# A change to a kernel

A Trainium2 kernel in raw Bass. Each change is traced through the code before it is run; then its result is given, and at the end why.

## The inputs

From the reference program:

~~~python
D_MODEL = 2048
BATCH = 1
SEQ = 256
DEPTH = 1
MIX_WIDTH = D_MODEL
HGRN_HEADS = 8
HGRN_KDIM = 128
HGRN_VDIM = MIX_WIDTH // 2 // HGRN_HEADS
HGRN_CHUNK = 64
ATTN_HEADS = 8
ATTN_HEAD_DIM = MIX_WIDTH // 2 // ATTN_HEADS
IDX_HEADS = 16
IDX_DIM = 64
DSA_TOPK = 256
DSA_QBLOCK = 64
N_MEM = 256
CROSS_HEADS = 4
CROSS_HEAD_DIM = 128
CROSS_WIDTH = CROSS_HEADS * CROSS_HEAD_DIM
D_FF = 4 * D_MODEL
EPS = 1e-6
HG_K = HGRN_HEADS * HGRN_KDIM
HG_V = HGRN_HEADS * HGRN_VDIM
ATT_W = ATTN_HEADS * ATTN_HEAD_DIM
SPLIT_SIZES = (HG_K, HG_K, HG_V, HG_V, ATT_W, ATT_W, ATT_W, IDX_HEADS * IDX_DIM, IDX_DIM, IDX_HEADS)
SPLIT_POINTS = tuple(int(p) for p in np.cumsum(SPLIT_SIZES)[:-1])
IN_WIDTH = int(sum(SPLIT_SIZES))
OUT_WIDTH = HG_V + ATT_W
DEPTH_2 = 2
MEM_LEN = 256
HEAD_DIM = 128
MIX_W = D_MODEL
MEM_HEADS = 4
MEM_W = MEM_HEADS * HEAD_DIM
POOL_W = MIX_W - MEM_W
POOL_WINDOWS = (2, 4, 8, 16)
POOL_GROUPS = len(POOL_WINDOWS)
POOL_GC = POOL_W // POOL_GROUPS
def setup_inputs(seed=0):
    out = dict(first_inputs(seed))
    for name, value in second_inputs(seed + 1).items():
        if name != "x":
            out[name + "_2"] = value
    return out
def setup_inputs(seed=0):
    import zlib
    import numpy as np
    out = dict(_drawn_inputs(seed))
    spreads = {}
    factors = {'hgrn_lb_logits': 8.0,
     'hgrn_onorm': 5.572,
     'attn_qnorm': 8.0,
     'attn_knorm': 8.0,
     'norm_cross': 8.0,
     'mem_norm': 8.0,
     'xq_norm': 8.0,
     'xk_norm': 8.0,
     'norm_mlp': 3.155,
     'norm_g_2': 2.871,
     'mem_norm_g_2': 8.0,
     'a_pool_scale_2': 4.517,
     'kv_norm_g_2': 8.0,
     'cmp_pe_2': 6.907}
    for name, (base, spread) in spreads.items():
        noise = np.random.default_rng([zlib.crc32(name.encode()), seed]).standard_normal(out[name].shape)
        drawn = base * np.exp(spread * noise) if base else spread * noise
        out[name] = __import__('jax').numpy.asarray(drawn.astype(out[name].dtype))
    for name, factor in factors.items():
        out[name] = (out[name] * factor).astype(out[name].dtype)
    return out
~~~

## The kernel

This version passes the check below. Parts that the changes do not touch are left out, as marked.

~~~python
from contextlib import ExitStack
import concourse.bass as bass
from concourse import mybir
F32 = mybir.dt.float32
I32 = mybir.dt.int32
F32R = mybir.dt.float32r
ALU = mybir.AluOpType
ACT = mybir.ActivationFunctionType
AX = mybir.AxisListType.X
P = 128
D = 2048
KT = D // P
T = 256
TH = T // P
HD = 128
# ... lines 16 to 26 left out
CMP_LEN, CMP_STRIDE = 32, 16
N_CMP = (T - CMP_LEN) // CMP_STRIDE + 1
ROPE_THETA = 500000.0
ROT = HD // 4
# ... lines 31 to 39 left out
class Gemm:
    def __init__(self, b0, blocks, g0, groups, rows, width):
        self.b0, self.blocks, self.g0, self.groups, self.rows, self.width = b0, blocks, g0, groups, rows, width
# ... lines 43 to 48 left out
def plan_stream():
    order = [("hgrn_qf", 4, 4), ("hgrn_v", 2, 2), ("gate_q_k", 6, 6), ("idx_q", 2, 2), ("idx_tail", 1, 1, 4, 80),
# ... lines 51 to 55 left out
             ("cmp_kv", 2, 2), ("sel_k", 1, 1), ("sel_v", 1, 1), ("win_k", 1, 1), ("win_v", 1, 1),
             ("cmp_hid_k", 1, 1, 8, 256), ("nsa_gate", 1, 1, 4, 36), ("cmp_hid_v", 1, 1, 8, 256), ("nsa_q", 3, 3), ("nsa_zq", 3, 3), ("nsa_qm", 1, 1), ("nsa_zm", 1, 1),
# ... lines 58 to 64 left out
def build_program(nc, a):
    PLAN = plan_stream()
    ctx = ExitStack()
    with ctx:
        def sb(name, shape, dt=F32):
            return ctx.enter_context(nc.sbuf_tensor(name, shape, dt))
        def sem(name):
            return ctx.enter_context(nc.semaphore(name))
        proj_at = (nc.sbuf_base + 31) // 32 * 32
        proj = sb("proj", [P, 64, T])
        hidden = nc.alloc_sbuf_tensor_at("hidden", [P, 2, KT, T], F32R, offset=proj_at)
        hT = sb("hT", [P, KT, T])
        x_high = sb("x_high", [P, KT, T], F32R)
        x_low = sb("x_low", [P, KT, T], F32R)
        ring = sb("ring", [P, RING, CHUNK])
        w_high = sb("w_high", [P, UNITS, CHUNK // 2], F32R)
        w_low = sb("w_low", [P, UNITS, CHUNK // 2], F32R)
        scratch = sb("scratch", [P, 6144])
        heads_scratch = sb("heads_scratch", [P, 3072])
        ident = sb("ident", [P, P])
        ones = sb("ones", [P, P])
        gains = sb("gains", [P, 2, P])
        pe_cols = sb("pe_cols", [P, 2, CMP_LEN])
        lower = sb("lower", [P, 16])
        causal = sb("causal", [P, T])
        cmp_mask = sb("cmp_mask", [P, TH, 16])
        rstd = sb("rstd", [P, 2, 2 * T])
        scale_all = sb("scale_all", [P, T + 2 * TH])
        scale_rows_ = scale_all[:, 0:T]
        ikT = sb("ikT", [P, T])
        idx_w = sb("idx_w", [P, TH, 16])
# ... lines 96 to 102 stand in the diff
        kcmpT = sb("kcmpT", [P, 64])
        bank = [ctx.enter_context(nc.psum_tensor(f"bank{i}", [P, 512], F32)) for i in range(8)]
        landed = [sem(f"landed{i}") for i in range(RING)]
        units_used = sem("units_used")
        high_ready = sem("high_ready")
        low_ready = sem("low_ready")
        evacuated = sem("evacuated")
        mix_gain_in = sem("mix_gain_in")
        gains_in = sem("gains_in")
        gains_rest_in = sem("gains_rest_in")
        tokens_in = sem("tokens_in")
        tokens_rest_in = sem("tokens_rest_in")
        misc_in = sem("misc_in")
        out_stored = sem("out_stored")
        consts_ready = sem("consts_ready")
        pool_order = sem("pool_order")
        dve_order = sem("dve_order")
        act_order = sem("act_order")
        gains_turned = sem("gains_turned")
        gains_ready = sem("gains_ready")
        rows_scaled = sem("rows_scaled")
        rows_squared = sem("rows_squared")
        rows_turned = sem("rows_turned")
        rows_high = sem("rows_high")
        rows_kept = sem("rows_kept")
        norm_squares = sem("norm_squares")
        norm_folded = sem("norm_folded")
        norm_sums = sem("norm_sums")
        norm_root = sem("norm_root")
        x_ready = sem("x_ready")
        h_high = sem("h_high")
# ... lines 134 to 173 left out
        rope_angle = sem("rope_angle")
        rope_sin = sem("rope_sin")
        rope_swapped = sem("rope_swapped")
        rope_done = sem("rope_done")
# ... lines 178 to 186 left out
        cmp_ready = sem("cmp_ready")
# ... lines 188 to 200 left out
        hgrn_v = proj[:, 48:56, :].rearrange("p a t -> p (a t)").rearrange("p (h n) -> p h n", h=TH)
        attn_v = proj[:, 0:8, :].rearrange("p a t -> p (a t)").rearrange("p (h n) -> p h n", h=TH)
        def values_at(tile):
            return proj[:, tile:tile + 4, :].rearrange("p a t -> p (a t)").rearrange("p (h n) -> p h n", h=TH)
        up_flat = heads_scratch[:, 1024:2048]
        up_rows = up_flat.rearrange("p (h n) -> p h n", h=TH)
        down_rows = proj[:, 32:48, :].rearrange("p a t -> p (a t)").rearrange("p (h n) -> p h n", h=TH)
        cross_v, mem_v0, sel_v, win_v, mem_v1 = (values_at(t) for t in (12, 52, 12, 20, 60))
# ... lines 209 to 224 left out
        rope_c, rope_s = (scratch[0:ROT, c:c + T] for c in (4848, 5104))
# ... lines 226 to 239 left out
        hidT = scratch[:, 4608:4608 + 16 * N_CMP].rearrange("p (c m n) -> p c m n", c=2, m=2)
        hid_rows = heads_scratch[0:4 * N_CMP, 2048:2560].rearrange("p (c n) -> p c n", c=2)
        n_blocks = CMP_LEN * 4 * N_CMP
        def blocks(c):
            return pair_tile(24 + 16 * c, 8)[:, 0:n_blocks].rearrange("p (l n) -> p l n", l=CMP_LEN)
        ROPE_TURNS = ([(proj[0:ROT, t:t + 2, :], 2, None) for t in (8, 10, 16, 18)]
                      + [(kcmpT[0:ROT, 0:4 * N_CMP].rearrange("p (m t) -> p m t", m=4), 4, CMP_LEN - 1)]
                      + [(proj[0:ROT, t:t + 2, :], 2, None) for t in range(24, 36, 2)])
# ... lines 248 to 261 left out
        CAUSAL, FULL, CMP = (P, T), (T, T), (N_CMP + 1, N_CMP + 1)
        items = []
        for h in range(8):
            items.append(Item(proj[:, 24 + h, :], proj[:, 32 + h, :], attn_v[:, :, h * HD:h * HD + HD],
                              CAUSAL, proj[:, 24 + h, :], mask=[sel_bias[:, h_, :] for h_ in range(TH)]))
        DSA = range(0, 8)
        for h in range(4):
            items.append(Item(proj[:, 16 + h, :], proj[:, 8 + h, :], cross_v[:, :, h * HD:h * HD + HD],
                              FULL, proj[:, 28 + h, :]))
        CROSS = range(8, 12)
        for h in range(4):
            items.append(Item(proj[:, 24 + h, :], proj[:, 48 + h, :], mem_v0[:, :, h * HD:h * HD + HD],
                              FULL, proj[:, 24 + h, :]))
        MEM0 = range(12, 16)
        for h in range(12):
            kv = h // 3
            for branch in range(3):
                q = proj[:, 24 + h, :]
                gate = nsa_gates[:, :, 3 * h + branch]
                if branch == 0:
                    it = Item(q, kcmpT[:, kv * N_CMP:kv * N_CMP + N_CMP + 1], vcmp[:, kv, :], CMP, None,
                              mask=[cmp_mask[:, h_, :] for h_ in range(TH)], gate=gate, last=False)
                elif branch == 1:
                    it = Item(q, proj[:, 8 + kv, :], sel_v[:, :, kv * HD:kv * HD + HD], CAUSAL, None,
                              mask=causal_at, gate=gate, first=False, last=False)
                else:
                    it = Item(q, proj[:, 16 + kv, :], win_v[:, :, kv * HD:kv * HD + HD], CAUSAL, q,
# ... lines 289 to 291 left out
        for h in range(4):
            items.append(Item(proj[:, 48 + h, :], proj[:, 56 + h, :], mem_v1[:, :, h * HD:h * HD + HD],
                              FULL, proj[:, 48 + h, :]))
        MEM1 = range(52, 56)
        outs_before = [sum(it.last for it in items[:n]) for n in range(len(items) + 1)]
        operands, x_made = [("mix", 4), ("cross_mem", 4), ("mem0", 4), ("mix_y", 4), ("cross", 4),
                            ("mem1", 4), ("cross_y", 1), ("mlp", 4), ("pool", 4), ("pooled", 4), ("pool_y", 4), ("kv", 4),
                            ("nsa", 4), ("nsa_y", 4)], {}
        total = 0
        for name, n in operands:
            x_made[name] = total
            total += n
        def hg_tiles(hg):
            return pair_tile(2 * hg), pair_tile(8 + 2 * hg)
        def pair_tile(n, step=2):
            return proj[:, n:n + step, :].rearrange("p a t -> p (a t)")
        def units_of(*names):
            return [(name, k) for name in names for k in range(8 * PLAN[name].blocks)]
        def side_by_side(units, steps):
            return [units[len(units) * n // steps:len(units) * (n + 1) // steps] for n in range(steps)]
        GATED_FIRST = (3, 0, 1, 2)
        BESIDE_MEM0 = units_of("pool_in")[:16]
        FIRST_COLS = 512
        FIRST_LOW = 2
        LEAD = 6
        LAG = 3
        TURN_UNITS = 2
        TRAIL = 2
        LEAD_FROM = (0, 0, 0, 1, 2, 3, 4, 5, 6)
        EARLY_LEAD_FROM = tuple(range(9))
        FIRST_LEAD_FROM = (0, 1, 4, 5, 6, 7, 8, 9, 10)
        MLP_SUMS_AT = 9
        TURN_AT = 2
# ... lines 325 to 330 stand in the diff
        ROPE_NEEDED = {NSA[0]: 6, NSA[1]: len(ROPE_TURNS)}
        HEADS_NORMED = {**{DSA[2 * n]: 5 + n for n in range(4)}, CROSS[0]: 10, CROSS[2]: 12}
        SILU_STEP = 46
        HGRN_OUT_STEPS, IDX_STEPS = 6, IDX_HEADS
        HGRN_OUT_AT, HGRN_SUM_AT, HGRN_DONE_AT = ([3 * m + k for m in range(4)] for k in range(3))
        ONE_BANK_HEADS = 6
        def idx_bank(n):
            return 4 if n < ONE_BANK_HEADS else 4 + n % 2
        BESIDE_INDEX = units_of("attn_v")
        BESIDE_MIX_HEADS = units_of("cross_k", "cross_v")
        BESIDE_DSA = units_of("mem_k0", "mem_v0")
        BESIDE_CROSS = units_of("mem_k1", "mem_v1")
        CROSS_HEADS = 12
        CROSS_Y = 8
        BESIDE_CHAINS = ("gate_q_k", "idx_q", "attn_v", "cross_k", "cross_v", "mem_k0", "mem_v0", "cross_q", "mem_k1",
                         "mem_v1", "pool_zm", "nsa_zq", "nsa_qm", "nsa_zm")
        TOKENS_FIRST = ("attn_v", "cross_v", "mem_v0", "mem_v1")
        NEW_ROWS = {"cross_k": 8, "mem_k0": 16, "mem_k1": 24}
        NEW_OPERAND = {"nsa_gate": "nsa"}
        BESIDE_NSA = units_of("nsa_zq", "nsa_qm", "nsa_zm")
        @block.sync
        def _(sp):
            x_rows = a["x"].rearrange("a (h p) n -> p (a h) n", p=P)
            mem_rows = a["mem"].rearrange("a (h p) n -> p (a h) n", p=P)
            mem2_rows = a["mem_2"].rearrange("a (h p) n -> p (a h) n", p=P)
            sp.dma_start(tokens[:, :, 0:FIRST_COLS], x_rows[:, :, 0:FIRST_COLS]).then_inc(tokens_in, 16)
            def load_other_gains():
                row = 0
                for name, n, view in (("kv_norm_g_2", 16, "(r c) -> r c"), ("final_g_2", 16, "(r c) -> r c"),
                                      ("a_pool_scale_2", 12, "l (r c) -> (l r) c"), ("hgrn_lb_logits", 16, "l (r c) -> (l r) c"),
                                      ("hgrn_onorm", 1, None), ("attn_qnorm", 1, None), ("attn_knorm", 1, None),
                                      ("xq_norm", 1, None), ("xk_norm", 1, None)):
                    rows = a[name].rearrange(view, c=P) if view else a[name]
# ... lines 364 to 366 left out
            def stream(name, source):
                g = PLAN[name]
                def block_of(n, b, more):
                    for j in range(4):
                        need = 8 * b + 2 * j - 2 * RING + 2
                        if need > 0:
                            if name in FROM_RING and b == g.b0:
                                sp.wait_ge(units_used, need)
                            else:
                                sp.wait_ge(low_ready, need + more)
                        dst = ring[:, j, 0:g.rows * g.width].rearrange("p (k n) -> p k n", k=g.rows)
# ... lines 378 to 384 left out
                peel = g.blocks if g.blocks < 3 or name in ("out0", "nsa_q") else int(g.b0 == 0)
# ... lines 386 to 439 left out
            stream("sel_v", columns(w_kv, 1536))
            stream("win_k", columns(w_kv, 2048))
            stream("win_v", columns(w_kv, 2560))
# ... lines 443 to 448 left out
            stream("nsa_q", columns(w_b, 0))
            stream("nsa_zq", columns(w_b, 1572))
            stream("nsa_qm", columns(w_b, 3108))
            stream("nsa_zm", columns(w_b, 3620))
            sp.wait_ge(h_turned, 8)
            sp.wait_ge(x_ready, x_made["nsa"] + 4)
            sp.dma_start(final_gain, spread(a["final_g_2"].rearrange("(o n) -> o n", o=1), 0, P)).then_inc(final_gain_in, 16)
            stream("out1", columns(w_out2[D:2 * D, :], 0))
            out_rows = a["out"].rearrange("a (h p) n -> p (a h) n", p=P)
            for piece, h in ((0, 0), (0, 1), (1, 0)):
                cols = slice(1024 * piece, 1024 * piece + 1024)
                sp.wait_ge(final_rows[h], piece + 1)
                sp.dma_start(out_rows[:, h, cols], tokens[:, h, cols]).then_inc(out_stored, 16)
            sp.wait_ge(out_stored, 64)
        @block.gpsimd
        def _(pool):
            count = [0]
            def then(ins):
                count[0] += 1
                ins.then_inc(pool_order, 1)
                pool.wait_ge(pool_order, count[0])
            def select(out, pattern, base, per_row, op=ALU.is_ge, fill=0.0):
                then(pool.affine_select(out=out, in_=out, compare_op=op, fill=fill, base=base,
                                        pattern=pattern, channel_multiplier=per_row))
            then(pool.memset(ident[:, :], 0.0))
            select(ident[:, :], [[-1, P]], 0, 1, ALU.not_equal, 1.0)
            pool.memset(ones[:, :], 1.0)
            pool.memset(eps_col[:, 0:1], EPS)
            pool.memset(eps_col[:, 1:2], 1.5707963267948966)
            pool.memset(eps_col[:, 2:3], 0.0).then_inc(consts_ready, 1)
            then(pool.memset(causal[:, :], 0.0))
            select(causal[:, :], [[-1, T]], P, 1, fill=HIDE)
            then(pool.memset(cmp_mask[:, :, :], 0.0))
# ... lines 482 to 492 stand in the diff
                v = level_mask[:, n, :].rearrange("p (b w) -> p b w", w=w)
                select(v, [[-2 * w, CHUNK_T // w], [0, w]], 0, 1)
                select(v, [[2 * w, CHUNK_T // w], [0, w]], w - 1, -1)
            then(pool.memset(hg_reset, 1.0))
            v = hg_reset.rearrange("p (c t) -> p c t", t=CHUNK_T)
            pool.memset(v[:, :, 0], 0.0).then_inc(consts_ready, 1)
            def low_parts(name):
                g = PLAN[name]
                pieces = 4 if name in BESIDE_CHAINS else 2
                if name in HID:
                    pool.wait_ge(low_ready, 8 * g.b0)
                    pool.sem_inc(low_ready, 8)
                    return
                def block_of(b, more, more_blocks=False):
                    for u in range(8):
                        r0, rows = g.unit(u)
                        n = rows * g.width // pieces
# ... lines 510 to 515 stand in the diff
                            first = r0 * g.width + k * n
                            last = pool.tensor_tensor(w_low[:, u % UNITS, part], ring[:, u // 2, first:first + n],
                                                      w_high[:, u % UNITS, part], ALU.subtract)
                        last.then_inc(low_ready, 1)
                peel = g.blocks if g.blocks < 3 else int(g.b0 == 0)
                for n in range(peel):
                    block_of(g.b0 + n, 0)
                if peel < g.blocks:
                    with pool.Fori(0, g.blocks - peel) as i:
                        block_of(g.b0 + peel, i * 8, True)
            for name in PLAN:
                low_parts(name)
        @block.tensor
        def _(pe):
            def group_free(g, more=0):
                if g >= 2:
                    pe.wait_ge(evacuated, g - 1 + more)
            def parts(u, g):
                rows = g.unit(u)[1]
                return (w[:, u % UNITS, 0:rows * g.width].rearrange("p (k n) -> p k n", k=rows)
                        for w in (w_high, w_low))
            def accumulate(out, w, x, start, stop, tokens_first=False):
                (wh, wl), (xh, xl) = w, x
                for n, (a_, b_) in enumerate(((wh, xh), (wh, xl), (wl, xh))):
                    lhs, rhs = (b_, a_) if tokens_first else (a_, b_)
                    mm = pe.matmul(out, lhs, rhs, start=start and n == 0, stop=stop and n == 2,
                                   skip_group_check=True)
                return mm
            def features_unit(g, b, u, pair, x, first, of, more=0):
                pe.wait_ge(low_ready, 8 * b + u + 1 + more)
                wh, wl = parts(u, g)
                r0, rows = g.unit(u)
                for k in range(rows):
                    kt = first + r0 + k
                    for f in range(g.width // P):
# ... lines 551 to 555 left out
            def tokens_unit(g, b, u, pair, x, first, of, more=0):
                pe.wait_ge(low_ready, 8 * b + u + 1 + more)
                wh, wl = parts(u, g)
                r0, rows = g.unit(u)
                for k in range(rows):
                    kt = first + r0 + k
                    xh, xl = x(kt)
                    for h in range(TH):
                        t = slice(h * P, h * P + P)
                        mm = accumulate(pair[h][:, 0:g.width], (wh[:, k, :], wl[:, k, :]), (xh[:, t], xl[:, t]),
                                        start=(kt == 0), stop=(kt == of - 1), tokens_first=True)
                mm.then_inc(units_used, 1)
            def narrow_unit(g, b, u, pair, x, first, of):
                pe.wait_ge(low_ready, 8 * b + u + 1)
                wh, wl = parts(u, g)
                r0, rows = g.unit(u)
                for k in range(rows):
                    kt = first + r0 + k
                    mm = accumulate(pair[0][0:g.width, 0:T], (wh[:, k, :], wl[:, k, :]), x(kt),
# ... lines 575 to 578 left out
            def product(name, unit, x, made=None, ready=x_ready, sums=None, begun=0, sums_at=7):
                g = PLAN[name]
                def block_of(n, more, more_groups, wait):
                    group_free(g.g0 + n, more_groups)
                    for u in range(8):
# ... lines 584 to 587 left out
                        unit(g, g.b0 + n, u, pair_of(g.g0 + n), x, 4 * (u // 2), KT, more)
# ... lines 589 to 650 left out
            def turn_probs(n):
# ... lines 652 to 655 left out
                for h in range(TH):
                    for s in range(TH):
                        w = min(P, (N_CMP if it.widths == CMP else it.widths[h]) - s * P)
# ... lines 659 to 663 left out
            def weigh_values(n):
# ... lines 665 to 671 left out
                if it.widths == CMP:
                    mm = pe.matmul(o, it.v[0:N_CMP, :], pT[0:N_CMP, P:3 * P], start=it.first, stop=it.last,
# ... lines 674 to 700 left out
            def attend(which, units=(), trail=()):
                for n, beside in enumerate(side_by_side(units, len(which) + LAG + 1)):
                    for name, k in beside:
# ... lines 704 to 706 left out
                    if n < len(which) and which[n] in ROPE_NEEDED:
                        pe.wait_ge(rope_done, ROPE_NEEDED[which[n]])
# ... lines 709 to 736 left out
            def hgrn_step(s, more):
                pe.wait_ge(hg_operands, s + 1 + more)
                pe.wait_ge(hg_placed, 5 + max(s - 1, 0) + more)
# ... lines 740 to 787 left out
            def index_logits(n):
# ... lines 789 to 796 left out
                q = proj[:, 40 + n // 2, :]
# ... lines 798 to 801 left out
            for n, beside in enumerate(side_by_side(BESIDE_INDEX, HGRN_OUT_STEPS + IDX_STEPS)):
                for name, k in beside:
# ... lines 804 to 820 left out
            def heads(pairs, units):
                for first, steps in batches(pairs, units):
                    for k, beside in enumerate(steps):
                        for name, u in beside:
# ... lines 825 to 893 left out
                            norm_sum(columns=True)
                        tokens_unit(g, g.b0 + n, u, pair_of(g.g0 + n), operand, 4 * (u // 2), KT)
                        if n and u == TURN_AT:
                            turn_up(4 * part + n - 1)
                g = PLAN[f"down{part}"]
                for n in range(4):
                    group_free(g.g0 + n)
                    last = part == 3 and n == 3
                    for u in range(8):
                        if n == 0 and u % 2 == 0:
                            pe.wait_ge(hidden_ready, 4 * part + 1 + u // 2 + 1)
                        if last and u == 1:
                            add_down_rows(n, pair_of(g.g0 + n))
                        (features_unit if last else tokens_unit)(g, g.b0 + n, u, pair_of(g.g0 + n), hidden_tile,
                                                                 4 * (u // 2), KT)
                        if n == 0 and u == TURN_AT:
                            turn_up(4 * part + 3)
                        if part == 3 and n and u == TURN_AT:
                            turn_down(n - 1)
            product("pool_qm", features_unit, operand, made=x_made["pool"], sums=norm_sum)
            product("pool_zm", features_unit, operand)
            pe.wait_ge(evacuated, PLAN["pool_zm"].g0)
            attend(MEM0, BESIDE_MEM0)
            product("pool_in", features_unit, operand, begun=2)
            g = PLAN["pool_mix"]
            for u in range(8):
                j = u // 2
                if u % 2 == 0:
                    group_free(g.g0 + j)
                    pe.wait_ge(x_ready, x_made["pooled"] + j + 1)
                features_unit(g, g.b0, u, pair_of(g.g0 + j),
# ... lines 925 to 953 stand in the diff
                        one_unit(*unit)
                g = PLAN[name]
                group_free(g.g0)
                pe.wait_ge(blocks_built, c + 1)
                hid = bank[2 * (g.g0 % 2)][0:4 * N_CMP, 0:g.width]
                for u in range(8):
                    if u % 2 == 0:
                        pe.wait_ge(landed[u // 2], 16 * (g.b0 + 1))
                    for k in range(4):
                        l = 4 * u + k
                        at = (l % 8) * g.width
                        mm = pe.matmul(hid, blocks(c)[:, l, :], ring[:, u // 2, at:at + g.width], start=(l == 0),
                                       stop=(l == CMP_LEN - 1))
# ... lines 967 to 973 stand in the diff
                        mm = pe.transpose(bank[6][:, n:n + 4 * N_CMP], hid_rows[:, c, m * P:m * P + P],
                                          ident[0:4 * N_CMP, 0:4 * N_CMP])
                mm.then_inc(hid_turned, 1)
            def second_layer():
                pe.wait_ge(hid_act, 3)
                for m in range(2):
                    pe.matmul(bank[7][:, 0:4 * N_CMP], cmp_w2[:, 0, m, :], hidT[:, 0, m, :], start=(m == 0), stop=(m == 1))
                for kv in range(4):
                    for m in range(2):
                        mm = pe.matmul(bank[5][0:N_CMP, kv * P:kv * P + P],
# ... lines 984 to 995 stand in the diff
                for h in range(TH):
                    mm = pe.transpose(bank[4][:, 36 * h:36 * h + 36], gate_rows[:, h * P:h * P + P], ident[0:36, 0:36])
                mm.then_inc(gates_turned, 1)
            def turn_h(i):
                pe.wait_ge(evacuated, PLAN["out0"].g0 + 4)
                pe.wait_ge(silu_ready, 5)
                if i:
                    pe.wait_ge(h_kept, i)
                for k in range(4):
# ... lines 1005 to 1013 stand in the diff
                    beside[n]()
                if n in H_TURN_AFTER:
                    turn_h(H_TURN_AFTER.index(n))
            pe.wait_ge(h_kept, 8)
            attend(range(NSA[0], MEM1[-1] + 1), BESIDE_NSA[ROPED:-TRAIL], BESIDE_NSA[-TRAIL:])
            product("out1", tokens_unit, operand, made=x_made["nsa_y"])
        @block.scalar
        def _(act):
            count = [0]
            def then(ins):
                count[0] += 1
                ins.then_inc(act_order, 1)
                act.wait_ge(act_order, count[0])
            made = [0]
            gemm_of = {b: g for g in PLAN.values() for b in range(g.b0, g.b0 + g.blocks)}
            last_unit = 8 * len(gemm_of)
            def high_unit(g, b, u, more=0):
                r0, rows = g.unit(u)
                n = rows * g.width
                if u % 2 == 0:
                    act.wait_ge(landed[u // 2], 16 * (b + 1) + 2 * more)
                if g is PLAN["nsa_gate"] and u < UNITS:
                    act.wait_ge(units_used, PLAN["win_v"].made())
                elif g is PLAN["nsa_q"] and b == g.b0 and u < UNITS:
                    act.wait_ge(units_used, 8 * PLAN["nsa_gate"].b0 + UNITS + u + 1)
                elif 8 * b + u >= UNITS:
                    act.wait_ge(units_used, 8 * b + u + 1 - UNITS + more)
                act.activation(w_high[:, u % UNITS, 0:n], ring[:, u // 2, r0 * g.width:r0 * g.width + n], ACT.Copy)\
                   .then_inc(high_ready, 1)
            def high(count):
# ... lines 1044 to 1118 left out
            def heads(pairs, units, rows=None, late=None):
                for first, steps in batches(pairs, units):
                    batch = range(first, first + BATCH)
                    for n, beside in zip(batch, steps):
                        square_heads(n)
                        high(len(beside))
# ... lines 1125 to 1174 left out
            def keep_turned(n):
# ... lines 1176 to 1179 left out
                r = N_CMP if it.widths == CMP else P
                c = slice(P, 3 * P) if it.widths == CMP else (slice(P, 4 * P) if it.widths == CAUSAL else slice(0, 4 * P))
                act.activation(probsT[0:r, n % 2, c], bank[6][0:r, c], ACT.Copy).then_inc(turned_kept, 1)
            def attend(which, units=()):
                first, end = which[0], which[-1] + 1
                for k, beside in enumerate(side_by_side(units, len(which) + LAG + 1)):
                    n = first + k
                    high(len(beside))
# ... lines 1188 to 1246 left out
            for n, beside in enumerate(side_by_side(BESIDE_INDEX, HGRN_OUT_STEPS + IDX_STEPS)):
                high(len(beside))
# ... lines 1249 to 1312 left out
            for n, units in enumerate((1, 2, 1, 2)):
# ... lines 1314 to 1326 left out
            act.wait_ge(rope_angle, 1)
            act.activation(rope_s[:, :], rope_s[:, :], ACT.Sin).then_inc(rope_sin, 1)
            act.activation(rope_c[:, :], rope_c[:, :], ACT.Sin, scale=-1.0, bias=eps_col[0:ROT, 1:2]).then_inc(rope_sin, 1)
            high(8)
            high_parts("win_k")
            for u in range(8):
                if u < UNITS:
                    high(1)
                else:
                    act.wait_ge(units_used, 8 * PLAN["win_v"].b0 + u + 1)
                h_high_parts(0, G_2B, 2 * u, 2)
            for c, name in enumerate(HID):
# ... lines 1339 to 1344 left out
                act.activation(hid_rows[:, c, :], bank[2 * (g % 2)][0:4 * N_CMP, 0:PLAN[name].width], ACT.Silu)\
# ... lines 1346 to 1350 left out
            act.activation(hidT.rearrange("p c m n -> p (c m) n"),
                           bank[6][:, 0:256].rearrange("p (a n) -> p a n", a=4)[:, :, 0:4 * N_CMP],
# ... lines 1353 to 1358 left out
            for i, n in enumerate(H_TURN_AFTER):
# ... lines 1360 to 1407 left out
        def _(dve):
            count = [0]
            def then(ins):
                count[0] += 1
                ins.then_inc(dve_order, 1)
                dve.wait_ge(dve_order, count[0])
# ... lines 1414 to 1433 left out
            def tiles(t0):
                return lambda n, c, b: dve.tensor_copy(
                    proj[:, bass.ds(n * 4 + (t0 + 2 * c), 2), :].rearrange("p a t -> p (a t)"), b[:, :])
            def rows(v):
                return lambda n, c, b: dve.tensor_copy(v[:, c, bass.ds(n * 512, 512)], b[:, :])
            def keys(t0):
                return lambda n, c, b: dve.tensor_scalar(
                    proj[:, bass.ds(n * 4 + (t0 + 2 * c), 2), :].rearrange("p a t -> p (a t)"), b[:, :], -ATT_SCALE,
                    None, ALU.mult)
            def scaled_keys(t0):
                return lambda n, c, b: dve.scalar_tensor_tensor(
                    out=proj[:, bass.ds(n * 4 + (t0 + 2 * c), 2), :], in0=two(b), scalar=-ATT_SCALE, in1=scale_two,
                    op0=ALU.mult, op1=ALU.mult)
            def scaled_tiles(t0):
                return lambda n, c, b: dve.tensor_tensor(proj[:, bass.ds(n * 4 + (t0 + 2 * c), 2), :], two(b),
# ... lines 1449 to 1535 left out
            def operand_rows(name, cols, keep_h=False, after={}):
                for n in range(KT // 2):
# ... lines 1538 to 1551 left out
                    for work in after.get(n, ()):
                        work()
            def read_out_ended(beside, places):
                for name, u in beside:
# ... lines 1556 to 1563 left out
            def heads(pairs, units, places, between=(), late=None):
                parts = side_by_side(between, len(pairs))
                for first, steps in batches(pairs, units):
                    for k, beside in enumerate(steps):
# ... lines 1568 to 1570 left out
                        read_out_ended(beside, places)
# ... lines 1572 to 1608 left out
            def attend(which, units=(), places=None, works={}):
                first, end = which[0], which[-1] + 1
                for k, beside in enumerate(side_by_side(units, len(which) + LAG + 1)):
                    n = first + k
                    read_out_ended(beside, places)
# ... lines 1614 to 1635 left out
            def first_low(u):
                dve.wait_ge(high_ready, u + 1)
                dve.tensor_tensor(w_low[:, u, :], ring[:, 0, 1024 * u:1024 * u + 1024], w_high[:, u, :], ALU.subtract)\
                   .then_inc(low_ready, 1)
# ... lines 1640 to 1642 left out
            operand_rows("mix", G_MIX, keep_h=True, after={0: (lambda: first_low(0),), 1: (lambda: first_low(1),), 2: (other_gains,)})
# ... lines 1644 to 1651 left out
            for c in range(2):
                dve.wait_ge(hg_act, 4 + c)
                for t in range(4 * c, 4 * c + 4):
                    last = dve.tensor_scalar(proj[:, 8 + t, :], proj[:, 8 + t, :], lower[:, 8 + t:9 + t], lower[:, t:t + 1],
# ... lines 1656 to 1773 left out
            for n, beside in enumerate(side_by_side(BESIDE_INDEX, HGRN_OUT_STEPS + IDX_STEPS)):
                read_out_ended(beside, {"attn_v": scaled_rows(attn_v)})
# ... lines 1776 to 1801 left out
            operand_rows("cross_mem", G_MEM, after={3 + n: early[2 * n:2 * n + 2] for n in range(5)})
# ... lines 1803 to 1805 left out
            operand_rows("mem0", G_M2A, after={4 + n: (lambda n=n: normed_head(MIX_PAIRS[BATCH + n]),) for n in range(BATCH)})
# ... lines 1807 to 1815 left out
            operand_rows("mem1", G_M2B, after={1: (lambda: keep("cross_q", scaled_tiles(16)),)})
# ... lines 1817 to 1836 left out
            for part in range(4):
# ... lines 1838 to 1860 left out
                if part == 0:
                    keep("down0", rows(down_rows))
# ... lines 1863 to 1878 left out
            for n, win in enumerate(POOL_WINDOWS):
                then(dve.tensor_scalar(pair_tile(44 + n, 1), count_t, float(win), None, ALU.min))
# ... lines 1881 to 1885 left out
            def window(n):
                u = proj[:, 3 * n:3 * n + 3, :]
# ... lines 1888 to 1894 left out
                rc = spread(proj[:, 44 + n:45 + n, :], 1, 3)
                then(dve.tensor_tensor(src, src, rc, ALU.mult))
                then(dve.tensor_tensor(proj[:, 32 + 3 * n:35 + 3 * n, :], src, u, ALU.subtract))
# ... lines 1898 to 1910 left out
            def low_split(t, x, n):
                splits[0] += 1
                dve.wait_ge(split_high, splits[0])
                dve.tensor_tensor(flat(x_low, x, n), pair_tile(t, n), flat(x_high, x, n), ALU.subtract).then_inc(x_ready, 1)
            splits = [0]
            for n in range(4):
                low_split(32 + 3 * n, 3 * n, 3)
            pool_block(5)
            low_split(24, 12, 4)
            for j in range(4):
                g = PLAN["pool_mix"].g0 + j
                dve.wait_ge(silu_ready, 2 + (3 * j + 2) // 4)
                dve.wait_ge(units_used, PLAN["pool_mix"].made(j))
                for f in range(3):
                    t = 3 * j + f
                    last = dve.scalar_tensor_tensor(out=proj[:, 12 + t, :],
                                                    in0=bank[2 * (g % 2) + f // 2][:, (f % 2) * T:(f % 2) * T + T],
                                                    scalar=gains[:, 1, G_POOL.start + t:G_POOL.start + t + 1],
                                                    in1=proj[:, 12 + t, :], op0=ALU.mult, op1=ALU.mult)
                last.then_inc(evacuated, 1)
                if j > 1:
                    low_split(12 + 4 * (j - 2), 4 * (j - 2), 4)
            low_split(20, 8, 4)
            residual_and_operand("out0", 1, G_KV)
            def rotate(n):
                x, tiles_, t_from = ROPE_TURNS[n]
                if t_from is None:
                    c = spread(rope_c[:, :].rearrange("p (m t) -> p m t", m=1), 1, 2)
                    s = spread(rope_s[:, :].rearrange("p (m t) -> p m t", m=1), 1, 2)
                    view = lambda y: y[0:ROT, 0:2 * T].rearrange("p (m t) -> p m t", m=2)
                else:
# ... lines 1942 to 1954 stand in the diff
                col = stats[0:ROT, 0, 8:9]
                then(dve.tensor_copy(col, bank[6][0:ROT, 0:1]))
                ang, turns = rope_s[:, :], rope_c[:, :]
                then(dve.tensor_scalar(ang, bank[5][0:ROT, 0:T], col, None, ALU.mult))
                then(dve.tensor_scalar(turns, ang, 0.15915494309189535, 12582912.0, ALU.mult, ALU.add))
                then(dve.tensor_scalar(turns, turns, 12582912.0, None, ALU.subtract))
                for part in TWO_PI_PARTS:
                    then(dve.scalar_tensor_tensor(out=ang, in0=turns, scalar=-part, in1=ang, op0=ALU.mult, op1=ALU.add))
                then(dve.tensor_scalar(ang, ang, 3.1415925, -3.1415925, ALU.min, ALU.max))
                then(dve.tensor_scalar(turns, ang, -1.0, None, ALU.mult))
                dve.tensor_tensor(turns, turns, ang, ALU.max).then_inc(rope_angle, 1)
            def build_blocks(c):
                dve.wait_ge(evacuated, PLAN["cmp_kv"].g0 + c + 1)
                for kv in range(4):
                    z = proj[:, 4 * c + kv, :].rearrange("p (m r) -> p r m", r=CMP_STRIDE)
                    for half in range(2):
                        l = slice(CMP_STRIDE * half, CMP_STRIDE * half + CMP_STRIDE)
                        last = dve.tensor_tensor(blocks(c)[:, l, kv * N_CMP:kv * N_CMP + N_CMP],
                                                 z[:, :, half:half + N_CMP],
                                                 spread(pe_cols[:, c, l].rearrange("p (l n) -> p l n", n=1), 2, N_CMP),
                                                 ALU.add)
                last.then_inc(blocks_built, 1)
            def hidden_read(c):
                dve.wait_ge(hid_act, c + 1)
                dve.sem_inc(evacuated, 1)
            dve.wait_ge(misc_in, 32)
            dve.tensor_copy(rstd[0:1, 0, 0:T], pos_i[:, :]).then_inc(rope_pos, 1)
            scale_known()
            keep("cmp_kv", scaled_tiles(0))
            rope_angles()
            build_blocks(0)
            keep("sel_k", scaled_keys(8))
            build_blocks(1)
            keep("sel_v", scaled_rows(sel_v))
            dve.wait_ge(evacuated, PLAN["sel_v"].g0 + 1)
            dve.wait_ge(rope_sin, 2)
            for n in range(2):
                rotate(n)
            keep("win_k", scaled_keys(16))
            for p in range(8):
                last = h_low_parts(0, G_2B, 2 * p, 2)
# ... lines 1996 to 2001 stand in the diff
            dve.wait_ge(units_used, 8 * g.b0 + 4)
            hidden_read(0)
            dve.wait_ge(units_used, g.made())
            dve.tensor_tensor(gate_rows, bank[2 * (g.g0 % 2)][0:36, 0:T], scale_rows_[0:36, :], ALU.mult)\
               .then_inc(evacuated, 1)
            dve.wait_ge(evacuated, g.g0 + 1)
            hidden_read(1)
            dve.wait_ge(cmp_second, 1)
            dve.tensor_copy(vcmp[0:N_CMP, :, :].rearrange("p m d -> p (m d)"), bank[5][0:N_CMP, :])
            dve.tensor_scalar(kcmpT[:, 0:4 * N_CMP], bank[7][:, 0:4 * N_CMP], -ATT_SCALE, None,
                              ALU.mult).then_inc(cmp_ready, 1)
            dve.wait_ge(cmp_ready, 1)
            g, queries = PLAN["nsa_q"], scaled_tiles(24)
            for b in range(3):
                read_out(g, b, 0, lambda n, c, from_bank: queries(b, c, from_bank))
                if b == 0:
                    rotate(4)
                dve.wait_ge(evacuated, g.g0 + b + 1)
                for n in (5 + 2 * b, 6 + 2 * b):
                    rotate(n)
            dve.wait_ge(silu_ready, 5)
            places = {"nsa_zq": scaled_tiles(36), "nsa_qm": scaled_tiles(48), "nsa_zm": scaled_tiles(52)}
            def gate_y(c):
                t, z = NSA_Y[c]
                dve.wait_ge(silu_ready, 6 + c)
                dve.tensor_tensor(pair_tile(t, 4), pair_tile(t, 4), pair_tile(z, 4), ALU.mult).then_inc(y_gated, 1)
            def low_y(c):
                dve.wait_ge(y_high, c + 1)
                dve.tensor_tensor(flat(x_low, 4 * c, 4), pair_tile(NSA_Y[c][0], 4), flat(x_high, 4 * c, 4), ALU.subtract)\
                   .then_inc(x_ready, 1)
            def gate_kept(c, outs):
# ... lines 2033 to 2093 left out
~~~

## The check

Each version is built for the chip and then run in the instruction-level simulator with its race detector on. The run must end, and the outputs must be finite and agree with the reference within bounds. A version can fail by a data race, a semaphore race, a deadlock, NaN or inf, wrong values, a read of memory that it has not written, or a refusal by the build. The simulator fills memory that was never written with NaN and refuses most reads of bytes that still belong to an earlier tile. The race detector takes semaphore waits and drains, with what follows from them, as order. Queue order serves between TensorE's matmuls and transposes, except in the row-tile case below; on another engine it does not order a compute instruction's write after an earlier compute instruction's read, whatever the distance. It also counts as data races, when nothing orders them, two engines on one PSUM bank and 32-partition quadrant, reads included; two matmuls from different row tiles of one tiling mode into one bank and quadrant; and two Pool instructions in which different Q7 cores both read or both write the same 16 partitions, the cores being counted from each operand's start partition. A wait on an engine's compute instruction covers its earlier compute instructions. Most reads of SBUF or PSUM bytes last written under another tensor's name are refused, padding included.

## Change 1, to the kernel above

~~~diff
--- before.py
+++ after.py
@@ -96,7 +96,6 @@
         stats = sb("stats", [P, 2, 16])
         best = sb("best", [P, TH, 8])
         nsa_gates = sb("nsa_gates", [P, TH, 36])
-        swap = sb("swap", [ROT, ROT])
         inv_row = sb("inv_row", [1, ROT])
         eps_col = sb("eps_col", [P, 4])
         tok_rstd = sb("tok_rstd", [P, 8])
@@ -325,6 +324,7 @@
         ROPED = 2
         HID = ("cmp_hid_k", "cmp_hid_v")
         FROM_RING = ("nsa_gate", "nsa_q")
+        UNBROKEN = ("down0", "down1", "down2")
         NSA_Y = ((24, 36), (28, 40), (32, 44), (48, 52))
         H_TURN_AFTER = (11, 13, 14, 16, 18, 20, 21, 22)
         IDX_SQUARE_STEP, IDX_ROOT_STEP = 10, 14
@@ -482,11 +482,9 @@
             select(cmp_mask[:, :, :], [[P, TH], [-CMP_STRIDE, 16]], 1 - CMP_LEN, 1, fill=HIDE)
             pool.memset(cmp_mask[:, :, N_CMP], HIDE / 8)
             pool.memset(kcmpT[:, 4 * N_CMP:64], 0.0)
-            then(pool.memset(swap[:, :], 0.0))
-            select(swap[:, :], [[-1, ROT]], -ROT // 2, 1, ALU.not_equal, -1.0)
-            select(swap[:, :], [[-1, ROT]], ROT // 2, 1, ALU.not_equal, 1.0)
             for j in range(ROT):
-                last = pool.memset(inv_row[:, j:j + 1], float(ROPE_THETA ** (-(j % (ROT // 2)) * 2.0 / ROT)))
+                turn = float(ROPE_THETA ** (-(j % (ROT // 2)) * 2.0 / ROT))
+                last = pool.memset(inv_row[:, j:j + 1], -turn if j < ROT // 2 else turn)
             last.then_inc(consts_ready, 1)
             then(pool.memset(level_mask[:, :, :], 1.0))
             for n, w in enumerate(LEVELS):
@@ -510,6 +508,8 @@
                         if 8 * b + u < FIRST_LOW and g.b0 == 0 and not more_blocks:
                             pool.wait_ge(low_ready, u + 1)
                             continue
+                        if name not in UNBROKEN and 8 * b + u > 0:
+                            pool.wait_ge(low_ready, 8 * b + u + more)
                         pool.wait_ge(high_ready, 8 * b + u + 1 + more)
                         for k in range(pieces):
                             part = slice(k * n, k * n + n)
@@ -925,29 +925,14 @@
                               lambda kt: (x_high[:, 3 * j + kt, :], x_low[:, 3 * j + kt, :]), 0, 3)
             product("out0", features_unit, lambda kt: operand(4 * GATED_FIRST[kt // 4] + kt % 4), made=x_made["pool_y"])
             product("cmp_kv", features_unit, operand, made=x_made["kv"], sums=lambda: norm_sum(columns=True))
-            swaps = [0]
-            def swap_halves(x, width):
-                n = swaps[0]
-                if n >= 2:
-                    pe.wait_ge(rope_done, n - 1)
-                pe.matmul(bank[5 + n % 2][0:ROT, 0:width], swap[:, :], x, start=True, stop=True)\
-                  .then_inc(rope_swapped, 1)
-                swaps[0] += 1
             pe.wait_ge(rope_pos, 1)
             pe.matmul(bank[5][0:ROT, 0:T], ones[0:1, 0:ROT], rstd[0:1, 0, 0:T], start=True, stop=True)
             pe.matmul(bank[6][0:ROT, 0:2], inv_row[0:1, :], ones[0:1, 0:2], start=True, stop=True)\
               .then_inc(rope_pos, 1)
             product("sel_k", features_unit, operand)
             product("sel_v", tokens_unit, operand)
-            pe.wait_ge(rope_angle, 1)
-            pe.wait_ge(evacuated, PLAN["sel_v"].g0)
-            for t in (8, 10):
-                swap_halves(proj[0:ROT, t:t + 2, :], 2 * T)
             product("win_k", features_unit, operand)
             product("win_v", tokens_unit, operand)
-            pe.wait_ge(evacuated, PLAN["win_v"].g0)
-            for t in (16, 18):
-                swap_halves(proj[0:ROT, t:t + 2, :], 2 * T)
             for c, name in enumerate(HID):
                 if c:
                     for unit in units_of("nsa_gate"):
@@ -967,7 +952,7 @@
                     mm.then_inc(units_used, 1)
             def turn_hidden():
                 pe.wait_ge(hid_act, 2)
-                pe.wait_ge(rope_done, 4)
+                pe.wait_ge(rope_angle, 1)
                 for c in range(2):
                     for m in range(2):
                         n = 64 * (2 * c + m)
@@ -984,12 +969,6 @@
                                        hidT[:, 1, m, kv * N_CMP:kv * N_CMP + N_CMP], cmp_w2[:, 1, m, :],
                                        start=(kv == 0 and m == 0), stop=(m == 1), skip_group_check=True)
                 mm.then_inc(cmp_second, 1)
-            def swap_compressed():
-                pe.wait_ge(cmp_ready, 1)
-                swap_halves(kcmpT[0:ROT, 0:4 * N_CMP], 4 * N_CMP)
-            def swap_queries(n):
-                pe.wait_ge(evacuated, PLAN["nsa_q"].g0 + n // 2 + 1)
-                swap_halves(proj[0:ROT, 24 + 2 * n:26 + 2 * n, :], 2 * T)
             def turn_gates():
                 pe.wait_ge(evacuated, PLAN["nsa_gate"].g0 + 1)
                 pe.wait_ge(norm_root, 5)
@@ -1005,9 +984,7 @@
                     mm = pe.transpose(bank[4][:, k * P:k * P + P], hT[:, 4 * (i // 2) + k, (i % 2) * P:(i % 2) * P + P],
                                       ident[:, :])
                 mm.then_inc(h_turned, 1)
-            beside = {9: turn_hidden, 10: turn_gates, 12: second_layer, 15: swap_compressed}
-            for n, after in enumerate((17, 19, 25, 27, 32, 33)):
-                beside[after] = lambda n=n: swap_queries(n)
+            beside = {9: turn_hidden, 10: turn_gates, 12: second_layer}
             for n, (name, k) in enumerate(units_of("nsa_q") + BESIDE_NSA[:ROPED], 8):
                 one_unit(name, k)
                 if n in beside:
@@ -1942,13 +1919,13 @@
                     c, s = (spread(y[:, t_from:T:CMP_STRIDE].rearrange("p (m t) -> p m t", m=1), 1, 4)
                             for y in (rope_c, rope_s))
                     view = lambda y: y[0:ROT, 0:4 * N_CMP].rearrange("p (m t) -> p m t", m=4)
-                b = bank[5 + n % 2]
                 a_, b_ = view(rstd[:, 0, :]), view(rstd[:, 1, :])
                 if n:
                     dve.wait_ge(rope_done, n)
+                dve.stream_shuffle(b_, x, [(p + ROT // 2) % ROT for p in range(ROT)]).then_inc(rope_swapped, 1)
+                dve.tensor_tensor(a_, x, c, ALU.mult)
                 dve.wait_ge(rope_swapped, n + 1)
-                dve.tensor_tensor(a_, x, c, ALU.mult)
-                then(dve.tensor_tensor(b_, view(b), s, ALU.mult))
+                then(dve.tensor_tensor(b_, b_, s, ALU.mult))
                 dve.tensor_tensor(x, a_, b_, ALU.add).then_inc(rope_done, 1)
             def rope_angles():
                 dve.wait_ge(rope_pos, 2)
@@ -1996,6 +1973,7 @@
                 if p % 2:
                     last.then_inc(x_ready, 1)
             keep("win_v", scaled_rows(win_v))
+            dve.wait_ge(evacuated, PLAN["win_k"].g0 + 1)
             for n in (2, 3):
                 rotate(n)
             g = PLAN["nsa_gate"]
~~~

### Trace

1. Hunks in order.
 - The `swap` tensor (32 x 32 fp32) goes.
 - `UNBROKEN` is added.
 - The Pool setup loses the `swap` fills, and `inv_row` becomes negative for j < 16.
 - Pool `low_parts` gains a wait on `low_ready`.
 - PE loses `swap_halves` and its calls for tiles 8, 10, 16 and 18, along with waits on `rope_angle`, `evacuated` and `rope_done`.
 - `turn_hidden` waits `rope_angle` >= 1 instead of `rope_done` >= 4.
 - `swap_compressed` and `swap_queries` go, with their `beside` entries.
 - DVE `rotate` uses `stream_shuffle` into `b_`, and DVE itself increments `rope_swapped`.
 - DVE gains a wait on `evacuated` before `rotate(2)`.

2. Is the sign still right? The old matrix had -1 where p = j + 16 and +1 where p = j - 16. With `swap` as the stationary operand, out[j] = -x[j+16] for j < 16 and x[j-16] otherwise. The shuffle gives x[(p+16) % 32] with no sign. Row 3 of `inv_row` is now -turn, row 19 is +turn with the same frequency, since j % 16 agrees. Every angle for j < 16 flips, so sin flips, and x*c + shuffled*s gives x_j cos - x_(j+16) sin. The missing minus has moved into s.

3. Does the cosine survive negative angles? `turns` is rebuilt as the maximum of -ang and ang, so it is |ang|. ACT then takes Sin(-|ang| + pi/2), which is even. Range reduction adds 12582912, which is 1.5 * 2^23 and rounds negative quotients as well as positive ones. The clamp is symmetric. The compressed keys and queries use the same tables, so all eleven turns get one convention.

4. Is the shuffle legal? ROT = 128 // 4 = 32, so the mask has 32 entries, 0..15 mapping to 16..31 and back; the direction of the mask does not matter because this rotation is its own inverse. Source and destination start at partition 0 in SBUF, both fp32. The Trainium skill gives STREAM_SHUFFLE as a 32-way permute on VectorE with a 1x program. Shapes: n = 0 has x `[32, 2, 256]` and `b_` `[32, 2, 256]` from `rstd[:, 1, 0:512]`; n = 4 has `[32, 4, 15]` on both sides, and the table slice 31:256:16 has 15 entries. They agree. Both later two-input operations also start at partition 0, so the quadrant hang clause does not arise.

5. Order inside `rotate`, given that same-engine order covers neither RAW nor WAR here. The shuffle reads x and writes `b_`, incrementing `rope_swapped`. The `a_` product reads x. `dve.wait_ge(rope_swapped, n + 1)` closes the read of `b_` in the next product. That product is inside `then`, whose wait covers it and the earlier `a_` product. Only then does the add read both and overwrite x. In the next turn, `dve.wait_ge(rope_done, n)` stands above the shuffle, so `b_` is not overwritten while the previous add reads it. For n = 10 the values are 10, 11 and final 11. Only DVE increments `rope_swapped` now, so no other increment can meet the wait.

6. What precedes the first shuffle, since PE's ordering has vanished? `rotate(0)` follows `evacuated` >= sel_v.g0+1 and `rope_sin` >= 2. The first covers the DVE write of tiles 8..11 by `keep("sel_k")`, and all DVE work before that increment, `scale_known` and `rope_angles` among it. The second covers both tables. The position row in `rstd[0:1, 0]` was read by PE before `rope_pos` reached 2, which `rope_angles` awaits. Any older PE reader of `rstd` lies before the sel_v products that this evacuation needed.

7. Who writes the other x tiles? For n = 2 and 3, tiles 16..19 come from win_k, one group. `dve.wait_ge(evacuated, PLAN["win_k"].g0 + 1)` is the same count that PE formerly awaited as win_v.g0, and the increment stands earlier on DVE, so it cannot stall. For n = 4, `kcmpT` is followed by `dve.wait_ge(cmp_ready, 1)`. For b = 0, 1, 2 the queries wait `g.g0 + b + 1`, and the turns are 5,6; 7,8; 9,10 on tiles 24 to 35. All are covered.

8. Does the weaker `turn_hidden` wait expose bank 6? The printed DVE reads of banks 5 and 6 are now only in `rope_angles`: the column copy and the angle product. Each is inside `then`, and `rope_angle` is incremented by a later instruction. So the PE write to bank 6 follows both reads, and `second_layer` on bank 5, later in PE order, inherits it. ACT reads bank 6 for `hidT` after the transposes, and `second_layer` waits `hid_act` >= 3. The rotations between `rope_angle` and `rope_done` 4 no longer touch PSUM.

9. What did the removed `swap_compressed` protect? PE awaited `cmp_ready` there, after DVE had read banks 5 and 7. Now attention must get that order elsewhere. At NSA[0], PE waits `rope_done` >= 6; that increment comes after DVE passed `cmp_ready` 1, whose instruction follows the `vcmp` copy on DVE. Thus both bank reads and the `vcmp` write are ordered. Between those points the printed PE work writes bank 4 in `turn_gates` and `turn_h`, and banks 0 to 3 for products. NSA[1] waits 11, the full count. The body lines of the scores are left out, but the wait stands ahead of them.

10. Among the other removed PE waits: before win_k and before the hidden products. `group_free` waits `evacuated` >= g-1; for cmp_hid_k, with g0 = win_v.g0 + 1, this is win_v.g0, the same value as the deleted line. Its own `blocks_built` wait guards the block tiles. Nothing else went with those waits.

11. Can the new Pool wait stall? For global unit U, it asks `low_ready` >= U. U = 0 and 1 take the `continue` branch and DVE supplies 2. At U = 2 the wait is 2. In a Fori trip i, U = 8b + u + 8i, and exactly that many increments come from earlier Pool instructions and DVE's 2. A hidden block adds 8 through `sem_inc`, so nsa_gate starts at its own 8*b0, met. The wait only makes Pool finish its preceding unit; down0 to down2 skip it as before. No later PE event is required, and no foreign increment can substitute beyond the first two.

12. Setup on Pool: removing the `then` calls leaves the memsets of `inv_row` after the `cmp_mask` work. `last.then_inc(consts_ready, 1)` still happens once, on the thirty-second memset, and covers earlier Pool instructions. All these writes start at partition 0. SBUF shrinks by 128 bytes per partition.

13. Weighing: the riskiest new access is the shuffle into `rstd[:, 1]`, and its following in-place product. It is closed by `rope_done` before and `rope_swapped` after. The second risk, reuse of banks 5 to 7, is closed by `rope_angle` and `rope_done` 6. No fault remains from the printed lines; left-out users of `rstd` and of the upper banks are the residual doubt. The forecast is a pass.

Verdict before the run: it passes the check (chance of passing: 86 in 100).

### Result

The version passed the check. It also gave the right result on a Trainium2 chip.

## Why change 1 passed

A near version failed with a data race:

~~~text
RaceCondition: Single-core race (core 0)
READ(proj) without proper synchronization with prior op WRITE(proj) which is DVE instruction #929, but this READ is only synchronized with DVE instructions through #928.
Prior Instruction I-21821 : DVE TensorScalarPtr wait:S[units_used]>=632 out=[dt.float32@proj_set+4096:[[16384, 128], [1, 512]]] in=[dt.float32@bank0_set:[[512, 128], [1, 512]], -0.08838834764831845, dt.float32@scale_all_set:[[260, 128], [0, 2], [1, 256]]] op0=AluOpType.mult reverse0=False op1=AluOpType.mult reverse1=False apply_transpose=False is_tensor_scalar_addr=False is_scalar_tensor_tensor=True is_tensor_tensor_scan=False negate_second_output=False 
[cut]
~~~

From that version to this one:

~~~diff
--- before.py
+++ after.py
@@ -1974,4 +1974,5 @@
                     last.then_inc(x_ready, 1)
             keep("win_v", scaled_rows(win_v))
+            dve.wait_ge(evacuated, PLAN["win_k"].g0 + 1)
             for n in (2, 3):
                 rotate(n)
~~~

The weakest place is the read of tiles 16 to 19 by `rotate(2)` and `rotate(3)`. DVE writes those tiles through `keep("win_k", scaled_keys(16))`, and the new `stream_shuffle` reads them on the same engine. The VectorE page says that the DRAIN does not make a same-engine read-after-write safe, and the race detector takes semaphore waits and drains, with what follows from them, as order, so a wait or an explicit drain is needed here.

The old code had one by way of PE: PE awaited `evacuated` at `PLAN["win_v"].g0`, the swap matmul then incremented `rope_swapped`, and DVE awaited that before reading x. With DVE making its own shuffle, that chain is gone. For `rotate(2)`, `dve.wait_ge(rope_done, n)` reaches only back to `rotate(1)`, before the win_k writes.

The near version lacked `dve.wait_ge(evacuated, PLAN["win_k"].g0 + 1)`. Its message names a DVE write of `proj` from element 4096, which is tile 16 (16 x 256), taken from bank0 with the factor -0.0884: a win_k key write. The reader is cut off; it is likely the shuffle of `rotate(2)`. Being synchronized only through #928 fits the `rope_done` wait.

Turns 0 and 1, 4, and the queries each have a wait of their own: on sel_v's group, on `cmp_ready`, and on nsa_q's groups.

The trace in hindsight. Step 7 decided it: it asked who writes tiles 16 to 19 and closed on the added `evacuated` wait, with the right count, since win_k has one group and win_v.g0 is win_k.g0 + 1.

Step 2 is false in "Row 3 of `inv_row` is now -turn, row 19 is +turn": `inv_row` is [1, 32], so these are entries 3 and 19 of its only row. The sign argument holds.

Step 8 is false in saying that the printed DVE reads of banks 5 and 6 are now only in `rope_angles`: the `vcmp` copy also reads `bank[5][0:N_CMP, :]`, as step 9 itself notes. That copy waits `cmp_second` and so follows the writes of `second_layer`, and the order that step 8 argues for stands. Step 4 miscounts in "Both later two-input operations": three `tensor_tensor` calls follow the shuffle, and all start at partition 0. Step 9 places `turn_gates` too late: `beside` runs it at 10, before `second_layer` at 12, so it does not lie between the reads of banks 5 and 7 and NSA[0]. Neither slip changes a conclusion.

The pass settles, for the checker, the closing doubt about left-out users of `rstd` and the upper banks. Steps 6 and 9 leaned on left-out lines for older readers of `rstd` and for the body of `attend`.

To carry over. When an operation moves from another engine onto the one that wrote its input, find the semaphore chain that ran through the old engine and check that each read on the new engine still comes after a wait, or an explicit drain, that covers the producing write.
